# A change to a kernel

A Trainium2 kernel in Tile. Each change is traced through the code before it is run; then its result is given, and at the end why.

## The inputs

From the reference program:

~~~python
D_MODEL = 2048
BATCH = 1
SEQ = 256
DEPTH = 2
N_EVEN = (DEPTH + 1) // 2
N_ODD = DEPTH // 2
A_HEAD_DIM = 64
A_HEADS = D_MODEL // 128
A_KV_HEADS = A_HEADS // 8
A_WIDTH = A_HEADS * A_HEAD_DIM
A_KV_WIDTH = A_KV_HEADS * A_HEAD_DIM
WINDOW = 128
A_BLOCK = 128
ROPE_THETA = 10000.0
B_HEAD_DIM = 128
B_HEADS = (D_MODEL // 2) // B_HEAD_DIM
B_WIDTH = B_HEADS * B_HEAD_DIM
B_CHUNK = 16
LB_FLOOR = 1e-30
C_HEAD_DIM = 128
C_HEADS = D_MODEL // C_HEAD_DIM
C_WIDTH = C_HEADS * C_HEAD_DIM
C_BLOCK = 128
EVEN_SPLITS = [A_WIDTH, A_KV_WIDTH, A_KV_WIDTH, A_WIDTH, B_WIDTH, B_WIDTH, B_WIDTH, B_WIDTH]
EVEN_IN = sum(EVEN_SPLITS)
EVEN_MIX = A_WIDTH + B_WIDTH
ODD_IN = 4 * C_WIDTH
EPS = 1e-6
HEAD_DIM = 128
N_HEADS = D_MODEL // HEAD_DIM
BRANCH_WIDTH = N_HEADS * HEAD_DIM
DSWA_PATTERNS = ((128, 1), (512, 4), (2048, 16))
N_GROUPS = 3
DSWA_QBLOCK = 128
MOBA_BLOCK = 256
MOBA_TOPK = 3
MOBA_QCHUNK = 16
N_MIXERS = 2
N_A = (DEPTH + 1) // 2
N_B = DEPTH // 2
NEG = -1e30
def setup_inputs(seed=0):
    out = dict(first_inputs(seed))
    for name, value in second_inputs(seed + 1).items():
        if name != "x":
            out[name + "_2"] = value
    return out
def setup_inputs(seed=0):
    import zlib
    import numpy as np
    out = dict(_drawn_inputs(seed))
    spreads = {}
    factors = {'ln_even': 4.323,
     'q_norm_a': 8.0,
     'k_norm_a': 8.0,
     'sinks_a': 8.0,
     'g_norm_b': 6.285,
     'ln_odd': 5.235,
     'norm_w_2': 8.0,
     'mod_b_2': 5.685,
     'final_norm_w_2': 2.843}
    for name, (base, spread) in spreads.items():
        noise = np.random.default_rng([zlib.crc32(name.encode()), seed]).standard_normal(out[name].shape)
        drawn = base * np.exp(spread * noise) if base else spread * noise
        out[name] = __import__('jax').numpy.asarray(drawn.astype(out[name].dtype))
    for name, factor in factors.items():
        out[name] = (out[name] * factor).astype(out[name].dtype)
    return out
~~~

## The kernel

This version passes the check below. Parts that the changes do not touch are left out, as marked.

~~~python
from collections import deque
from contextlib import ExitStack
import numpy as np
import concourse.bass as bass
import concourse.tile as tile
from concourse import mybir
from concourse._compat import with_exitstack
F32 = mybir.dt.float32
F32R = mybir.dt.float32r
I32 = mybir.dt.int32
AF = mybir.ActivationFunctionType
ALU = mybir.AluOpType
AX = mybir.AxisListType
D = 2048
NT = 256
NKC = 16
EPS = 1e-6
NEG = -1e30
RAW_B, HI_B, LO_B = 7, 5, 4
PAGE_B, T2_B = 11, 11
WIDTH = {"E": 3, "O": 3, "D": 3, "M": 3}
C_ID, C_ONE, C_NONE, C_NU, C_LT, C_LE, C_LET, C_GTT, C_COS, C_SIN = (
    0, 128, 256, 384, 512, 640, 768, 896, 1024, 1088)
C_W = 1152
L_W = 1536
def _consts():
    i = np.arange(128)
    cp = np.zeros((128, C_W), np.float32)
    cp[:, C_ID:C_ID + 128] = np.eye(128)
    cp[:, C_ONE:C_ONE + 128] = 1.0
    cp[:, C_NONE:C_NONE + 128] = -1.0
    cp[:, C_NU:C_NU + 128] = -(i[:, None] > i[None, :]).astype(np.float32)
    cp[:, C_LT:C_LT + 128] = i[:, None] < i[None, :]
    cp[:, C_LE:C_LE + 128] = i[None, :] <= i[:, None]
    cp[:, C_LET:C_LET + 128] = i[:, None] <= i[None, :]
    cp[:, C_GTT:C_GTT + 128] = i[:, None] > i[None, :]
    half = 32
    inv = (1.0 / (np.float32(10000.0) ** (np.arange(half, dtype=np.float32) / np.float32(half))))
    ang = np.arange(NT, dtype=np.float32)[:, None] * inv.astype(np.float32)[None, :]
    cos = np.cos(ang).astype(np.float32).reshape(2, 128, half).transpose(1, 0, 2)
    sin = np.sin(ang).astype(np.float32).reshape(2, 128, half).transpose(1, 0, 2)
    cp[:, C_COS:C_COS + 64] = cos.reshape(128, 64)
    cp[:, C_SIN:C_SIN + 64] = sin.reshape(128, 64)
    ce = np.zeros((128, L_W), np.float32)
    for l in range(7):
        m = 1 << l
        same = (i[:, None] // (2 * m)) == (i[None, :] // (2 * m))
        ok = same & ((i[:, None] // m) % 2 == 0) & ((i[None, :] // m) % 2 == 1)
        ce[:, l * 128:(l + 1) * 128] = ok
    cd = np.zeros((128, L_W), np.float32)
    t = np.arange(NT)
    dist = t[:, None] - t[None, :]
    for g, ok in enumerate([(dist >= 0) & (dist <= 128), (dist >= 0) & (dist % 4 == 0),
                            (dist >= 0) & (dist % 16 == 0), dist >= 0]):
        dm = np.where(ok, dist, 1e33).astype(np.float32)
        cd[:, g * 384:g * 384 + 128] = dm[:128, :128]
        cd[:, g * 384 + 128:g * 384 + 384] = dm[128:, :]
    return cp, ce, cd
class Act:
    def __init__(self):
        self.hi = [None] * 4
        self.lo = [None] * 4
class Chunk:
    def __init__(self, w, c0, n, mode="x", bm=False, done=None, done_b=None, kind="in"):
        self.w, self.c0, self.n, self.mode, self.bm = w, c0, n, mode, bm
        self.done, self.done_b, self.kind = done, done_b, kind
        self.ps = None
        self.pieces = []
        self.started = set()
class Raw:
    def __init__(self, kind, src, k, n):
        self.kind, self.src, self.k, self.n = kind, src, k, n
        self.t = None
        self.left = 0
class Piece:
    def __init__(self, raw, k0, nk, n, kc0):
        self.raw, self.k0, self.nk, self.n, self.kc0 = raw, k0, nk, n, kc0
        self.hi = self.lo = None
class ModUnit:
    def __init__(self, raw, part, col, kg, j):
        self.raw, self.part, self.col, self.kg, self.j = raw, part, col, kg, j
@with_exitstack
def two_stacks_kernel(ctx: ExitStack, tc: tile.TileContext, A, out, layers="EODM"):
    nc = tc.nc
    V, S, G, PE = nc.vector, nc.scalar, nc.gpsimd, nc.tensor
    P = lambda **k: ctx.enter_context(tc.tile_pool(**k))
    p_c = P(name="c", bufs=1)
    p_act = P(name="act", bufs=12)
    p_raw = P(name="raw", bufs=RAW_B)
    p_hi = P(name="whi", bufs=HI_B)
    p_lo = P(name="wlo", bufs=LO_B)
    p_pg = P(name="pg", bufs=PAGE_B)
    p_t2 = P(name="t2", bufs=T2_B)
    p_sm = P(name="sm", bufs=40)
    p_ps = P(name="ps", bufs=2, space=bass.MemoryType.PSUM)
    p_pb = P(name="pb", bufs=4, space=bass.MemoryType.PSUM)
    p_dr = P(name="dr", bufs=1, space=bass.MemoryType.DRAM)
    def page(n="pg"):
        return p_pg.tile([128, 1024], F32, tag="pg", name=n)
    def t2(n="t2", dt=F32):
        return p_t2.tile([128, 512], dt, tag="t2", name=n)
    def sm(n="sm"):
        return p_sm.tile([128, 16], F32, tag="sm", name=n)
    def bank(n="bk"):
        return p_pb.tile([128, 512], F32, tag="b", name=n)
    def act32r(n):
        return p_act.tile([128, 4, 256], F32R, tag="a", name=n)
    def mm(o, l, r, start=True, stop=True, **k):
        PE.matmul(o, l, r, start=start, stop=stop, skip_group_check=True, **k)
    def tr(o, i):
        PE.transpose(o, i, ident)
    def act(o, i, f, **k):
        S.activation(o, i, f, **k)
    def tt(o, a, b, op):
        V.tensor_tensor(o, a, b, op=op)
    def ts(o, a, s1, s2, op0, op1=None):
        if op1 is None:
            V.tensor_scalar(o, a, s1, None, op0=op0)
        else:
            V.tensor_scalar(o, a, s1, s2, op0=op0, op1=op1)
    def stt(o, a, s, b, op0, op1):
        V.scalar_tensor_tensor(o, a, s, b, op0=op0, op1=op1)
    MUL, ADD, SUB, MAX, MIN = ALU.mult, ALU.add, ALU.subtract, ALU.max, ALU.min
    x = p_c.tile([128, 2, D], F32, name="x")
    cp = p_c.tile([128, C_W], F32, name="cp")
    mh = p_c.tile([128, 16], F32, name="mh")
    cs = p_c.tile([128, 16], F32, name="cs")
    x1 = p_c.tile([1, 128], F32, name="x1")
    cr = p_c.tile([128, 2], F32R, name="cr")
    ident = cp[:, C_ID:C_ID + 128]
    ones = cp[:, C_ONE:C_ONE + 128]
    pri, bg = deque(), deque()
    width = [2]
    def adv(g):
        try:
            next(g)
            return True
        except StopIteration:
            return False
    def pump(npri=1):
        for _ in range(npri):
            if pri and not adv(pri[0]):
                pri.popleft()
        for g in list(bg)[:width[0]]:
            if not adv(g):
                bg.remove(g)
    def flush_pri():
        while pri:
            if not adv(pri[0]):
                pri.popleft()
    def flush_until(cond, what):
        n = 0
        while not cond():
            pump()
            n += 1
            assert n < 4000, what
    units = deque()
    raws = deque()
    live_raw = [0]
    n_hi, n_lo = [0], [0]
    hi_ptr = deque()
    def dma_ahead(most=RAW_B):
        while raws and live_raw[0] < most:
            r = raws.popleft()
            r.t = p_raw.tile([128, 1024], F32, tag="r", name="raw")
            nc.sync.dma_start(r.t.rearrange("p (k n) -> p k n", n=r.n), r.src)
            live_raw[0] += 1
    def raw_done(r):
        r.left -= 1
        if r.left == 0:
            live_raw[0] -= 1
    def split_hi():
        while hi_ptr and n_hi[0] < HI_B and hi_ptr[0].raw.t is not None:
            p = hi_ptr.popleft()
            p.hi = p_hi.tile([128, 1024], F32R, tag="h", name="whi")
            act(p.hi, p.raw.t[:, p.k0 * p.n:(p.k0 + p.nk) * p.n], AF.Copy)
            n_hi[0] += 1
    def split_lo(maxmod=2):
        nm = 0
        while units:
            u = units[0]
            if u.raw.t is None:
                return
            if isinstance(u, ModUnit):
                if nm >= maxmod:
                    return
                nm += 1
                mod_unit(u)
            else:
                if n_lo[0] >= LO_B or u.hi is None:
                    return
                u.lo = p_lo.tile([128, 1024], F32R, tag="l", name="wlo")
                V.tensor_sub(u.lo, u.raw.t[:, u.k0 * u.n:(u.k0 + u.nk) * u.n], u.hi.bitcast(F32))
                n_lo[0] += 1
            units.popleft()
            raw_done(u.raw)
            dma_ahead()
    def ahead():
        split_hi()
        split_lo()
        dma_ahead()
        split_hi()
    def release(p):
        p.hi = p.lo = None
        n_hi[0] -= 1
        n_lo[0] -= 1
    mod_acc = {}
    mod_row = {}
    def mod_unit(u):
        key = (u.part, u.col)
        src = u.raw.t[:, u.j * 512:(u.j + 1) * 512]
        kc = u.kg * 2 + u.j
        if kc == 0:
            mod_acc[key] = t2("macc")
            ts(mod_acc[key], src, cs[:, 0:1], None, MUL)
        else:
            stt(mod_acc[key], src, cs[:, kc:kc + 1], mod_acc[key], MUL, ADD)
        if kc == NKC - 1:
            bg.appendleft(mod_fin(key))
    def mod_fin(key):
        (i, p), col = key
        acc = mod_acc.pop(key)
        c0 = p * D + col * 512
# ... lines 224 to 229 left out
        hi, lo = t2("mhi", F32R), t2("mlo", F32R)
# ... lines 231 to 236 left out
        bk = bank("mb")
# ... lines 238 to 243 left out
        if col == 0:
            mod_row[i, p] = p_dr.tile([D], F32, name=f"mod{i}{p}")
# ... lines 246 to 259 left out
    def silu_gen(ps, dst, after=None):
# ... lines 261 to 263 left out
        act(a, a, AF.Exp, scale=-1.0)
# ... lines 265 to 271 left out
        tt(a, a, ps, MUL)
        if after is not None:
            after()
    def silu2_gen(ps, dst):
        act(dst, ps, AF.Tanh, scale=0.5)
        yield
        stt(dst, dst, 1.0, ps, ADD, MUL)
    class Norm:
        def __init__(self, s_src, sh_src=None):
            self.s_src, self.sh_src = s_src, sh_src
            self.ss = None
            self.xs = [None] * 4
            self.sb = {}
            self.idx = [0, 0]
            self.h = {}
            self.r = {}
            self.sh = None
            self.ht = Act()
        def prefetch(self, c0, n):
            t = t2("sb")
            G.dma_start(t[:, 0:n], self.s_src()[c0:c0 + n].partition_broadcast(128))
            self.sb[c0] = t
        def load_shift(self):
            if self.sh_src is not None:
                self.sh = [page("sh"), page("sh")]
                for k in range(2):
                    G.dma_start(self.sh[k], self.sh_src()[k * 1024:(k + 1) * 1024].partition_broadcast(128))
        def chunk(self, c0, n, bs, last=True):
            if self.ss is None:
                self.ss = sm("ss")
                V.memset(self.ss, 0.0)
            q = c0 // 512
            if self.xs[q] is None:
                self.xs[q] = p_act.tile([128, 2, 512], F32, tag="a", name="xs")
            o = c0 - q * 512
            for b in bs:
                j = t2("junk")
                act(j[:, 0:n], x[:, b, c0:c0 + n], AF.Square,
                    accum_out=self.ss[:, b * 8 + self.idx[b]:b * 8 + self.idx[b] + 1])
                self.idx[b] += 1
            sb = self.sb[c0]
            if len(bs) == 2:
                tt(self.xs[q][:, :, o:o + n], x[:, :, c0:c0 + n],
                   sb[:, None, 0:n].to_broadcast([128, 2, n]), MUL)
            else:
                b = bs[0]
                tt(self.xs[q][:, b, o:o + n], x[:, b, c0:c0 + n], sb[:, 0:n], MUL)
        def rstd(self, b):
            r = sm("rstd")
            V.tensor_reduce(r[:, 0:1], self.ss[:, b * 8:b * 8 + 8], axis=AX.X, op=ADD)
            ts(r[:, 0:1], r[:, 0:1], 1.0 / D, EPS, MUL, ADD)
            G.tensor_tensor(r[:, 1:2], r[:, 0:1], mh[:, 0:1], op=ALU.pow)
            self.r[b] = r[:, 1:2]
        def hq(self, b):
            self.h[b] = [page("h"), page("h")]
            for q in range(4):
                o = self.h[b][q // 2][:, (q % 2) * 512:(q % 2) * 512 + 512]
                if self.sh is not None:
                    stt(o, self.xs[q][:, b, :], self.r[b],
                        self.sh[q // 2][:, (q % 2) * 512:(q % 2) * 512 + 512], MUL, ADD)
                else:
                    ts(o, self.xs[q][:, b, :], self.r[b], None, MUL)
        def T(self, b, q, ht):
            if ht.hi[q] is None:
                ht.hi[q] = act32r("hhi")
                ht.lo[q] = act32r("hlo")
            src = self.h[b][q // 2]
            bk = bank("hT")
            for j in range(4):
                c = (q % 2) * 512 + j * 128
                tr(bk[:, j * 128:(j + 1) * 128], src[:, c:c + 128])
            bv = bk.rearrange("p (k t) -> p k t", k=4)
            hi = ht.hi[q][:, :, b * 128:(b + 1) * 128]
            act(hi, bv, AF.Copy)
            V.tensor_sub(ht.lo[q][:, :, b * 128:(b + 1) * 128], bv, hi.bitcast(F32))
    yt = [Act()]
    def yT_gen(pg, q, gate=None):
        Y = yt[0]
        yield
        while gate is not None and not gate():
            yield
        yield
        yv = pg.rearrange("p (b f) -> p b f", b=2)
        Y.hi[q] = hi = act32r("yhi")
        lo = act32r("ylo")
        for k2 in range(2):
            bk = bank("yT")
# ... lines 359 to 366 left out
        Y.lo[q] = lo
    def yS_gen(pg, q, gate=None):
        Y = yt[0]
        yield
        while gate is not None and not gate():
            yield
        Y.hi[q] = hi = act32r("yhi")
        lo = act32r("ylo")
        src = pg.rearrange("p (k t) -> p k t", k=4)
        act(hi, src, AF.Copy)
        yield
        V.tensor_sub(lo, src, hi.bitcast(F32))
        Y.lo[q] = lo
    def v3(ps):
        return ps.rearrange("p (b f) -> p b f", b=2)
    def ev_T(ps, scale, dst):
        t = page("qkT")
        act(t, ps, AF.Copy, scale=scale)
        dst.append(t.rearrange("p (h t) -> p h t", h=4))
        yield
    def ev_copy(ps, dst):
        t = page("v")
        act(t, ps, AF.Copy)
        dst.append(t.rearrange("p (b f) -> p b f", b=2))
        yield
    def then(gen, f):
        yield from gen
        f()
    def ev_silu(ps, dst, view):
        t = page("sg")
        yield from silu_gen(ps, t)
        dst.append(t.rearrange(view, h=4))
    def ev_silu2(ps, dst, view):
        t = page("sg")
        yield from silu2_gen(ps, t)
        dst.append(view(t))
    def layer_E():
        cl = p_c.tile([128, L_W], F32, tag="cl", name="cl")
        W = A["w_in_even"][0]
        tb = t2("ropetab")
        ms = p_t2.tile([128, 512], F32, tag="t2", name="emisc")
# ... lines 408 to 420 left out
        def load():
            nc.sync.dma_start(cl, A["const_e"])
            G.dma_start(qw, A["q_norm_a"][0].partition_broadcast(128))
            G.dma_start(kw, A["k_norm_a"][0].partition_broadcast(128))
            G.dma_start(sinkb, A["sinks_a"][0].partition_broadcast(128))
            G.dma_start(gn, A["g_norm_b"][0].partition_broadcast(128))
            G.dma_start(lbt, A["lower_bounds"][0].rearrange("(h p) -> p h", p=128))
# ... lines 428 to 450 left out
        st = {}
        def rope(src, H, tab, outp):
            Ct, St = tab
            n = H * 64
# ... lines 455 to 519 left out
        def ev_g(ps, c):
            t = page("ag")
            yield from silu_gen(ps, t)
            while st["ny", c] < 4:
                yield
            y = st.pop(("y", c)).rearrange("p b f -> p (b f)")
            tt(y, y, t, MUL)
            bg.appendleft(yT_gen(y, c, gate=late))
# ... lines 528 to 611 left out
        def ev_bq(ps, hf):
            t = page("bq")
            yield from silu_gen(ps, t)
            st["bq", hf] = t
            bg.append(levels(hf))
        def ev_bi(ps, hf):
            t = page("bi")
            act(t, ps, AF.Copy)
            st["bi", hf] = t.rearrange("p (b f) -> p b f", b=2)
            yield
        def ev_bg(ps, hf):
            t = page("bg")
            yield from silu_gen(ps, t)
            t4 = t.rearrange("p (g d) -> p g d", d=128)
            tt(t4, t4, gn[:, None, :].to_broadcast([128, 8, 128]), MUL)
            st["bg", hf] = t.rearrange("p (b f) -> p b f", b=2)
        def levels(hf):
# ... lines 629 to 644 left out
            def expo(l):
                m = 1 << l
                E = page("E")
                act(vw(E, m)[:, :, 1, :], vw(Pp, m)[:, :, 1, :], AF.Exp)
                act(vw(E, m)[:, :, 0, :], vw(Sp, m)[:, :, 0, :], AF.Exp)
                return E
            def factors(l, E):
                m = 1 << l
                vE, vP, vS = vw(E, m), vw(Pp, m), vw(Sp, m)
                if l < 7:
                    nb = 512 // m
                    tt(vS[:, :, 0, :], vS[:, :, 0, :], vP[:, :, 1, m - 1:m].to_broadcast([128, nb, m]), ADD)
                    tt(vP[:, :, 1, :], vP[:, :, 1, :], vP[:, :, 0, m - 1:m].to_broadcast([128, nb, m]), ADD)
                tt(vE[:, :, 1, :], vE[:, :, 1, :], vw(q, m)[:, :, 1, :], MUL)
                tt(vE[:, :, 0, :], vE[:, :, 0, :], vw(k, m)[:, :, 0, :], MUL)
# ... lines 660 to 675 left out
            E = expo(0)
# ... lines 677 to 679 left out
            for l in range(1, 8):
# ... lines 681 to 684 left out
                E = En
# ... lines 686 to 726 left out
        c = lambda c0, n, f, mode="x", bm=False: ch.append(Chunk(W, c0, n, mode, bm, done=f))
        c(1024, 256, lambda ps: pri.append(ev_kv(ps)), bm=True)
        for k in range(2):
            c(3328 + 512 * k, 512, lambda ps, k=k: pri.append(ev_f(ps, k)), "w")
# ... lines 731 to 735 left out
        for k in range(2):
            c(1280 + 512 * k, 512, lambda ps, k=k: pri.append(ev_g(ps, k)))
        return ch, load
    def layer_O():
        W = A["w_in_odd"][0]
        def head(st, h):
            qT, kT, v, sg, y = st["q"][0], st["k"][0], st["v"][0], st["g"], st["y"]
            z = bank("z")
            mm(z[:, 0:256], kT[:, h, 0:128], qT[:, h, :])
            mm(z[:, 256:384], kT[:, h, 128:256], qT[:, h, 128:256])
            a = t2("oa")[:, 0:384]
            z = z[:, 0:384]
            act(a, z, AF.Abs)
            act(a, a, AF.Exp, scale=-1.0)
            act(a, a, AF.Ln, bias=1.0)
            yield
            nl = t2("onl")[:, 0:384]
            ls = t2("ols")[:, 0:384]
            stt(nl, z, 0.0, a, MAX, ADD)
            stt(ls, z, 0.0, a, MIN, SUB)
            dg = lambda t: t.rearrange("p (a b) -> p a b", b=128)[:, 0:3:2, :]
            lt = cp[:, None, C_LT:C_LT + 128].to_broadcast([128, 2, 128])
            tt(dg(nl), dg(nl), lt, MUL)
            yield
            yield
            rc = bank("rc")
            nu, no = cp[:, C_NU:C_NU + 128], cp[:, C_NONE:C_NONE + 128]
            mm(rc[:, 0:256], nu, nl[:, 0:256], stop=False)
            mm(rc[:, 128:256], no, nl[:, 256:384], start=False)
            mm(rc[:, 256:384], nu, nl[:, 256:384], start=False)
            tt(ls, ls, rc[:, 0:384], ADD)
            act(ls, ls, AF.Exp)
            yield
            tt(dg(ls), dg(ls), lt, MUL)
            yield
            yield
            while not st["g"]:
                yield
            o = bank("oO")
            vh = lambda b: v[:, b, h * 128:(h + 1) * 128]
            mm(o[:, 0:256], vh(0), ls[:, 0:256], stop=False)
            mm(o[:, 128:256], vh(1), ls[:, 256:384], start=False)
            tt(y[:, h, :], o[:, 0:256], st["g"][0][:, h, :], MUL)
            st["n"] += 1
            if st["n"] == 4:
                bg.appendleft(yS_gen(st["yp"], st["i"], gate=late if st["i"] >= 2 else None))
                st.clear()
            yield
        def start(st):
            st["yp"] = page("yO")
            st["y"] = st["yp"].rearrange("p (h t) -> p h t", h=4)
            for h in range(4):
                bg.append(head(st, h))
        ch = []
        for g in range(4):
# ... lines 791 to 795 left out
            add512(ch, W, 6144 + g * 512, False, lambda ps, st=st: pri.append(ev_silu(ps, st["g"], "p (h t) -> p h t")),
                   "w")
        return ch, None
    def add512(ch, W, c0, first, f, mode="x"):
        if not first:
            ch.append(Chunk(W, c0, 512, mode, False, done=f))
            return
        ch.append(Chunk(W, c0, 256, "x", True, done=lambda ps: None))
        a = ch[-1]
        ch.append(Chunk(W, c0 + 256, 256, "x", False, done=f))
        ch[-1].join = a
    def layer_DM(which):
        W = A["a_w_in_2"][0] if which == "D" else A["b_w_in_2"][0]
        NG = 3 if which == "D" else 1
        view = lambda a: a.rearrange("p (b f) -> p b f", b=2) if NG == 3 else a.rearrange("p (h t) -> p h t", h=4)
        cl_h = []
        def setup():
            if which == "D" or "D" not in layers:
                t = p_c.tile([128, L_W], F32, tag="cl", name="cld")
                nc.sync.dma_start(t, A["const_d"])
                cl_h.append(t)
                dm_const[:] = [t]
            else:
                cl_h.append(dm_const[0])
        def head(st, tri, g, h):
            hg = st["i"] * 4 + h
            slope = float(2.0 ** (-8.0 * (hg + 1) / 16))
            qT, kT, v = tri["q"][0], tri["k"][0], tri["v"][0]
            dm = cl_h[0][:, (g if which == "D" else 3) * 384:(g if which == "D" else 3) * 384 + 384]
            sp = bank("s")
            mm(sp[:, 0:128], qT[:, h, 0:128], kT[:, h, 0:128])
            mm(sp[:, 128:384], qT[:, h, 128:256], kT[:, h, :])
            s = t2("sD")
            stt(s[:, 0:384], dm, -slope, sp[:, 0:384], MUL, ADD)
            yield
            m = sm("mD")
            V.tensor_reduce(m[:, 0:1], s[:, 0:128], axis=AX.X, op=MAX, negate=True)
            V.tensor_reduce(m[:, 1:2], s[:, 128:384], axis=AX.X, op=MAX, negate=True)
            if g > 0:
                mo = st["m", h]
                tt(m[:, 0:2], m[:, 0:2], mo[:, 0:2], MIN)
                tt(m[:, 4:6], m[:, 0:2], mo[:, 0:2], SUB)
                act(m[:, 4:6], m[:, 4:6], AF.Exp)
            act(s[:, 0:128], s[:, 0:128], AF.Exp, bias=m[:, 0:1], accum_out=m[:, 2:3])
            act(s[:, 128:384], s[:, 128:384], AF.Exp, bias=m[:, 1:2], accum_out=m[:, 3:4])
            yield
            yield
            if g > 0:
                tt(mo[:, 2:4], mo[:, 2:4], m[:, 4:6], MUL)
                tt(m[:, 2:4], m[:, 2:4], mo[:, 2:4], ADD)
            if NG == 1:
                ts(m[:, 6:8], m[:, 2:4], 2.0, None, MUL)
                V.reciprocal(m[:, 8:10], m[:, 6:8])
                ts(s[:, 0:128], s[:, 0:128], m[:, 8:9], None, MUL)
                ts(s[:, 128:384], s[:, 128:384], m[:, 9:10], None, MUL)
                yield
                yield
            pb = bank("pT")
            for k in range(3):
                tr(pb[:, k * 128:(k + 1) * 128], s[:, k * 128:(k + 1) * 128])
            pT = t2("pTD")
            act(pT[:, 0:384], pb[:, 0:384], AF.Copy)
            yield
# ... lines 859 to 902 left out
        def start(st, tri, g):
            if g == 0:
                st["yp"] = page("yD")
                st["o"] = view(st["yp"])
            for h in range(4):
                bg.append(head(st, tri, g, h))
# ... lines 909 to 926 left out
    def late():
        return late_flag[0]
    def out_chunks(w, gate, nxt):
        ch = []
        for c0, n in ((0, 512), (512, 512), (1024, 512), (1536, 256), (1792, 256)):
            bm = c0 == 1792
            def evac(ps, bs, c0=c0, n=n, bm=bm):
                pv = v3(ps)[:, :, 0:n]
                gb = gates.pop(c0) if gate is not None and bs[-1] == 1 else gates.get(c0)
# ... lines 936 to 952 left out
                if not bm:
                    yield
                nxt.chunk(c0, n, bs)
                if bm:
                    nxt.rstd(bs[0])
                    if final[0]:
                        store(nxt, bs[0])
                    else:
                        nxt.hq(bs[0])
            k = Chunk(w, c0, n, "x", bm, kind="out")
            k.evac = evac
            if bm:
                def done_b(ps, b, evac=evac):
                    flush_pri()
                    for _ in evac(ps, [b]):
                        pass
# ... lines 969 to 971 left out
                k.done = lambda ps, evac=evac: pri.append(evac(ps, [0, 1]))
            ch.append(k)
        return ch
    final = [False]
    gates = {}
    def store(nn, b):
        ov = out[0].rearrange("(b p) f -> p b f", p=128)
        for q in range(4):
            o = t2("fo")
            ts(o, nn.xs[q][:, b, :], nn.r[b], None, MUL)
            nc.sync.dma_start(ov[:, b, q * 512:(q + 1) * 512], o)
    korder = {"E": (2, 3, 0, 1), "O": (0, 1, 2, 3), "D": (0, 1, 2, 3), "M": (0, 1, 2, 3)}
    def make_pieces(c, order=(0, 1, 2, 3)):
        wv = c.w.rearrange("(k p) n -> p k n", p=128)
        rk = 2 if c.n == 512 else 4
        for q in order:
            for r0 in range(q * 4, q * 4 + 4, rk):
                r = Raw("w", wv[:, r0:r0 + rk, c.c0:c.c0 + c.n], rk, c.n)
                r.left = 1
                c.pieces.append(Piece(r, 0, rk, c.n, r0))
        c.k_first, c.k_last = c.pieces[0].kc0, c.pieces[-1].kc0 + c.pieces[-1].nk - 1
        return c.pieces
    lay = {"E": layer_E, "O": layer_O, "D": lambda: layer_DM("D"), "M": lambda: layer_DM("M")}
    row = lambda k: (lambda: mod_row[k])
    norm_of = {
        "E": lambda: Norm(lambda: A["ln_even"][0]),
        "O": lambda: Norm(lambda: A["ln_odd"][0]),
        "D": lambda: Norm(row((0, 1)), row((0, 0))),
# ... lines 1000 to 1005 left out
    with tc.manual_schedule():
        S.preload_act_table_set("natural_log_exp_and_others")
        V.memset(mh, -0.5)
        xv = A["x"][0].rearrange("(b p) f -> p b f", p=128)
        def load_x(b):
            for k in range(2):
                nc.sync.dma_start(x[:, b, k * 1024:(k + 1) * 1024], xv[:, b, k * 1024:(k + 1) * 1024])
        plans = []
        norms = [norm_of[l]() for l in layers] + [norm_of["F"]()]
        for li, l in enumerate(layers):
# ... lines 1016 to 1025 left out
            for j, p in enumerate(ws):
                seq.append(p)
                while k < len(mu) and w0 + k * (w1 - w0) / len(mu) <= j:
                    seq.append(mu[k])
                    k += 1
# ... lines 1031 to 1033 left out
            for u in seq:
                units.append(u)
                if isinstance(u, Piece):
                    hi_ptr.append(u)
                if id(u.raw) not in seen:
                    seen.add(id(u.raw))
                    raws.append(u.raw)
        def silu_c():
            G.dma_start(cs, A["c_2"][0].rearrange("(p k) -> p k", k=16))
            yield
            e1, e2 = sm("c1"), sm("c2")
            act(e1, cs, AF.Abs)
            act(e1, e1, AF.Exp, scale=-1.0)
            act(e1, e1, AF.Ln, bias=1.0)
            yield
            stt(e2, cs, 0.0, e1, MIN, SUB)
            act(e2, e2, AF.Exp)
            yield
            tt(cs, cs, e2, MUL)
        norm = norms[0]
        lnr = [page("lnr"), page("lnr")]
        for k in range(2):
            S.dma_start(lnr[k][0:1, :], norm.s_src()[k * 1024:(k + 1) * 1024].unsqueeze(0))
        V.memset(x1, 1.0)
        load_x(0)
        nc.sync.dma_start(cp, A["const_p"])
        dma_ahead(4)
        load_x(1)
        dma_ahead()
        act(cr, cp[:, C_ONE:C_ONE + 2], AF.Copy)
        lnp = p_ps.tile([128, 1024], F32, tag="m", name="lnb")
        for q in range(4):
            bk = lnp[:, q * 512:(q + 1) * 512] if q < 2 else bank("lnb")
            norm.sb[q * 512] = bk
            mm(bk, x1, lnr[q // 2][0:1, (q % 2) * 512:(q % 2) * 512 + 512])
        del lnr, bk, lnp
        def norm_x(b):
            for c0 in range(0, D, 512):
                norm.chunk(c0, 512, [b])
            norm.rstd(b)
            norm.hq(b)
        norm_x(0)
        def mm_step(c, p, bs, act_, kcs=None):
            flush_until(lambda: (split_hi(), split_lo(), dma_ahead(), p.lo is not None)[-1], "split")
            if c.ps is None:
                while len(pri) > 1 and getattr(c, "join", None) is None:
                    pump()
                c.ps = c.join.ps if getattr(c, "join", None) is not None else \
                    p_ps.tile([128, 1024], F32, tag="m", name="ps")
                c.off = 256 if getattr(c, "join", None) is not None else 0
            hi = p.hi.rearrange("p (k n) -> p k n", n=p.n)
            lo = p.lo.rearrange("p (k n) -> p k n", n=p.n)
            for k in range(p.nk):
                kc = p.kc0 + k
                ah, al = act_.hi[kc // 4][:, kc % 4, :], act_.lo[kc // 4][:, kc % 4, :]
                if c.mode == "x":
                    pv = c.ps.rearrange("p (b f) -> p b f", b=2)
                    for b in bs:
                        o = pv[:, b, c.off:c.off + c.n]
                        w = slice(b * 128, (b + 1) * 128)
                        st_ = kc == c.k_first
                        mm(o, ah[:, w], hi[:, k, :], start=st_, stop=False)
                        mm(o, ah[:, w], lo[:, k, :], start=False, stop=False)
                        mm(o, al[:, w], hi[:, k, :], start=False, stop=kc == c.k_last)
                else:
                    pv = c.ps.rearrange("p (f t) -> p f t", f=4)
                    for f in range(4):
                        w = slice(f * 128, (f + 1) * 128)
                        st_ = kc == c.k_first and f % 2 == 0
                        mm(pv[:, f, :], hi[:, k, w], ah, start=st_, stop=False)
                        mm(pv[:, f, :], hi[:, k, w], al, start=False, stop=False)
                        mm(pv[:, f, :], lo[:, k, w], ah, start=False, stop=kc == c.k_last)
        for li, (l, ch, setup, oc, po) in enumerate(plans):
            norm, nxt = norms[li], norms[li + 1]
            width[0] = WIDTH[l]
            yt[0] = Act()
            late_flag[0] = False
            if setup is not None:
                setup()
            for ci, c in enumerate(ch):
                if ci == len(ch) - 1:
                    width[0] = 4
                if c.bm:
                    ht = norm.ht
                    if li == 0:
                        for q in range(3):
                            norm.T(0, q, ht)
                            ahead()
                        norm_x(1)
                        norm.sb.clear()
                    hooks = {(0, 0): [(0, 3)], (0, 3): [(1, 0)], (1, 0): [(1, 1)], (1, 1): [(1, 2)], (1, 2): [(1, 3)]}
                    for b in range(2):
                        for j, p in enumerate(c.pieces):
                            for tb_, tq in hooks.get((b, j), []):
                                norm.T(tb_, tq, ht)
                            mm_step(c, p, [b], ht)
                            if b == 1:
                                release(p)
                            pump()
                            ahead()
                    norm.h.clear()
                    norm.sh = None
                    norm.xs = None
                else:
                    for j, p in enumerate(c.pieces):
                        mm_step(c, p, [0, 1], ht)
                        release(p)
                        if ci == len(ch) - 1:
                            q = p.kc0 // 4
                            if p.kc0 + p.nk == (q + 1) * 4:
                                ht.hi[q] = ht.lo[q] = None
                                if q == 1:
                                    late_flag[0] = True
                        pump()
                        ahead()
                c.done(c.ps)
                if li == 0 and ci == 0:
                    bg.append(silu_c())
                c.ps = None if getattr(ch[min(ci + 1, len(ch) - 1)], "join", None) is not c else c.ps
            for c in ch:
                c.ps = None
# ... lines 1155 to 1157 left out
            def prefetch(c):
                if gate_of[l] is not None:
                    t = t2("gate")
                    G.dma_start(t[:, 0:c.n], mod_row[gate_of[l]][c.c0:c.c0 + c.n].partition_broadcast(128))
                    gates[c.c0] = t
                nxt.prefetch(c.c0, c.n)
            def need(q):
                flush_until(lambda: yt[0].lo[q] is not None, f"y{q}")
            def run(c, ps_, bs=(0, 1), rel=True):
                for p in ps_:
                    need(p.kc0 // 4)
                    mm_step(c, p, bs, yt[0])
                    if rel:
                        release(p)
                    pump()
                    ahead()
# ... lines 1174 to 1184 left out
            prefetch(oc[3])
            flush_until(lambda: not bg, "bg")
            run(oc[2], po[2])
            oc[2].done(oc[2].ps)
            oc[2].ps = None
            prefetch(oc[4])
            nxt.load_shift()
            run(oc[3], po[3])
            oc[3].done(oc[3].ps)
            oc[3].ps = None
            run(oc[4], po[4], [0], rel=False)
            oc[4].done_b(oc[4].ps, 0)
            for q in range(4):
                run(oc[4], po[4][q:q + 1], [1])
                yq = korder[l][q]
                yt[0].hi[yq] = yt[0].lo[yq] = None
                if q > 0 and not final[0]:
                    nxt.T(0, q - 1, nxt.ht)
            oc[4].done_b(oc[4].ps, 1)
            oc[4].ps = None
            nxt.sb.clear()
            gates.clear()
_INS = ['x', 'ln_even', 'w_in_even', 'q_norm_a', 'k_norm_a', 'sinks_a', 'lower_bounds', 'g_norm_b', 'w_out_even',
        'ln_odd', 'w_in_odd', 'w_out_odd', 'c_2', 'norm_w_2', 'mod_w_2', 'mod_b_2', 'a_w_in_2', 'a_w_out_2',
        'b_w_in_2', 'b_w_out_2', 'final_norm_w_2']
def kernel(**inputs):
    import concourse.bacc as _bacc
    import concourse.tile as _tile
    from concourse import mybir as _mybir
    from concourse.bass_utils import run_bass_kernel_spmd as _run
    nc = _bacc.Bacc("TRN2", target_bir_lowering=False, num_devices=1)
    arrays, aps = {}, {}
    src = {n: np.ascontiguousarray(inputs[n]) for n in _INS}
    src["const_p"], src["const_e"], src["const_d"] = _consts()
    for name, a in src.items():
        arrays[f"in_{name}_dram"] = a
        aps[name] = nc.dram_tensor(f"in_{name}_dram", a.shape, _mybir.dt.from_np(a.dtype), kind="ExternalInput").ap()
    o = nc.dram_tensor("out_0_dram", (1, NT, D), F32, kind="ExternalOutput").ap()
    with _tile.TileContext(nc) as tc:
        two_stacks_kernel(tc, aps, o)
    r = _run(nc, [arrays], core_ids=[0])
    return r.results[0]["out_0_dram"]
~~~

## The check

Each version is built for the chip and then run in the instruction-level simulator with its race detector on. The run must end, and the outputs must be finite and agree with the reference within bounds. A version can fail by a data race, a semaphore race, a deadlock, NaN or inf, wrong values, a read of memory that it has not written, or a refusal by the build. The simulator fills memory that was never written with NaN and refuses most reads of bytes that still belong to an earlier tile. Tile gives a tile its slot at its first write; tiles of one tag take their slots in the order in which the code first writes them, while other ready work may be reordered; a deadlock over slots is found when the kernel is built. The race detector takes semaphore waits and drains, with what follows from them, as order. Queue order serves between TensorE's matmuls and transposes, except in the row-tile case below; on another engine it does not order a compute instruction's write after an earlier compute instruction's read, whatever the distance. It also counts as data races, when nothing orders them, two engines on one PSUM bank and 32-partition quadrant, reads included; two matmuls from different row tiles of one tiling mode into one bank and quadrant; and two Pool instructions in which different Q7 cores both read or both write the same 16 partitions, the cores being counted from each operand's start partition. A wait on an engine's compute instruction covers its earlier compute instructions. Most reads of SBUF or PSUM bytes last written under another tensor's name are refused, padding included.

## Change 1, to the kernel above

~~~diff
--- before.py
+++ after.py
@@ -17,19 +17,16 @@
 EPS = 1e-6
 NEG = -1e30
 RAW_B, HI_B, LO_B = 7, 5, 4
-PAGE_B, T2_B = 11, 11
+PAGE_B, T2_B = 11, 13
 WIDTH = {"E": 3, "O": 3, "D": 3, "M": 3}
-C_ID, C_ONE, C_NONE, C_NU, C_LT, C_LE, C_LET, C_GTT, C_COS, C_SIN = (
-    0, 128, 256, 384, 512, 640, 768, 896, 1024, 1088)
-C_W = 1152
-L_W = 1536
+C_ID, C_ONE, C_GTT, C_LT, C_LE, C_LET, C_COS, C_SIN = 0, 128, 256, 384, 512, 640, 768, 832
+C_W = 896
+L_W = 1024
 def _consts():
     i = np.arange(128)
     cp = np.zeros((128, C_W), np.float32)
     cp[:, C_ID:C_ID + 128] = np.eye(128)
     cp[:, C_ONE:C_ONE + 128] = 1.0
-    cp[:, C_NONE:C_NONE + 128] = -1.0
-    cp[:, C_NU:C_NU + 128] = -(i[:, None] > i[None, :]).astype(np.float32)
     cp[:, C_LT:C_LT + 128] = i[:, None] < i[None, :]
     cp[:, C_LE:C_LE + 128] = i[None, :] <= i[:, None]
     cp[:, C_LET:C_LET + 128] = i[:, None] <= i[None, :]
@@ -53,8 +50,7 @@
     for g, ok in enumerate([(dist >= 0) & (dist <= 128), (dist >= 0) & (dist % 4 == 0),
                             (dist >= 0) & (dist % 16 == 0), dist >= 0]):
         dm = np.where(ok, dist, 1e33).astype(np.float32)
-        cd[:, g * 384:g * 384 + 128] = dm[:128, :128]
-        cd[:, g * 384 + 128:g * 384 + 384] = dm[128:, :]
+        cd[:, g * 256:g * 256 + 256] = dm[128:, :]
     return cp, ce, cd
 class Act:
     def __init__(self):
@@ -91,7 +87,7 @@
     p_lo = P(name="wlo", bufs=LO_B)
     p_pg = P(name="pg", bufs=PAGE_B)
     p_t2 = P(name="t2", bufs=T2_B)
-    p_sm = P(name="sm", bufs=40)
+    p_sm = P(name="sm", bufs=16)
     p_ps = P(name="ps", bufs=2, space=bass.MemoryType.PSUM)
     p_pb = P(name="pb", bufs=4, space=bass.MemoryType.PSUM)
     p_dr = P(name="dr", bufs=1, space=bass.MemoryType.DRAM)
@@ -125,10 +121,9 @@
     cp = p_c.tile([128, C_W], F32, name="cp")
     mh = p_c.tile([128, 16], F32, name="mh")
     cs = p_c.tile([128, 16], F32, name="cs")
-    x1 = p_c.tile([1, 128], F32, name="x1")
-    cr = p_c.tile([128, 2], F32R, name="cr")
+    lnT = p_c.tile([128, NKC], F32, name="lnT")
+    cr = p_c.tile([128, 256], F32R, name="cr")
     ident = cp[:, C_ID:C_ID + 128]
-    ones = cp[:, C_ONE:C_ONE + 128]
     pri, bg = deque(), deque()
     width = [2]
     def adv(g):
@@ -169,8 +164,8 @@
         r.left -= 1
         if r.left == 0:
             live_raw[0] -= 1
-    def split_hi():
-        while hi_ptr and n_hi[0] < HI_B and hi_ptr[0].raw.t is not None:
+    def split_hi(most=HI_B):
+        while hi_ptr and n_hi[0] < most and hi_ptr[0].raw.t is not None:
             p = hi_ptr.popleft()
             p.hi = p_hi.tile([128, 1024], F32R, tag="h", name="whi")
             act(p.hi, p.raw.t[:, p.k0 * p.n:(p.k0 + p.nk) * p.n], AF.Copy)
@@ -296,19 +291,21 @@
                 self.sh = [page("sh"), page("sh")]
                 for k in range(2):
                     G.dma_start(self.sh[k], self.sh_src()[k * 1024:(k + 1) * 1024].partition_broadcast(128))
-        def chunk(self, c0, n, bs, last=True):
+        def squares(self, b, c0, n):
             if self.ss is None:
                 self.ss = sm("ss")
                 V.memset(self.ss, 0.0)
+            j = t2("junk")
+            act(j[:, 0:n], x[:, b, c0:c0 + n], AF.Square,
+                accum_out=self.ss[:, b * 8 + self.idx[b]:b * 8 + self.idx[b] + 1])
+            self.idx[b] += 1
+        def chunk(self, c0, n, bs, last=True):
             q = c0 // 512
             if self.xs[q] is None:
                 self.xs[q] = p_act.tile([128, 2, 512], F32, tag="a", name="xs")
             o = c0 - q * 512
             for b in bs:
-                j = t2("junk")
-                act(j[:, 0:n], x[:, b, c0:c0 + n], AF.Square,
-                    accum_out=self.ss[:, b * 8 + self.idx[b]:b * 8 + self.idx[b] + 1])
-                self.idx[b] += 1
+                self.squares(b, c0, n)
             sb = self.sb[c0]
             if len(bs) == 2:
                 tt(self.xs[q][:, :, o:o + n], x[:, :, c0:c0 + n],
@@ -326,7 +323,11 @@
             self.h[b] = [page("h"), page("h")]
             for q in range(4):
                 o = self.h[b][q // 2][:, (q % 2) * 512:(q % 2) * 512 + 512]
-                if self.sh is not None:
+                if (self.sh is None and q % 2 == 1) or (self.sh is not None and q >= 2):
+                    act(o, self.xs[q][:, b, :], AF.Copy, scale=self.r[b])
+                    if self.sh is not None:
+                        G.tensor_tensor(o, o, self.sh[q // 2][:, (q % 2) * 512:(q % 2) * 512 + 512], op=ADD)
+                elif self.sh is not None:
                     stt(o, self.xs[q][:, b, :], self.r[b],
                         self.sh[q // 2][:, (q % 2) * 512:(q % 2) * 512 + 512], MUL, ADD)
                 else:
@@ -749,21 +750,28 @@
             act(a, a, AF.Exp, scale=-1.0)
             act(a, a, AF.Ln, bias=1.0)
             yield
-            nl = t2("onl")[:, 0:384]
             ls = t2("ols")[:, 0:384]
-            stt(nl, z, 0.0, a, MAX, ADD)
             stt(ls, z, 0.0, a, MIN, SUB)
+            stt(a, z, 0.0, a, MAX, ADD)
             dg = lambda t: t.rearrange("p (a b) -> p a b", b=128)[:, 0:3:2, :]
             lt = cp[:, None, C_LT:C_LT + 128].to_broadcast([128, 2, 128])
-            tt(dg(nl), dg(nl), lt, MUL)
-            yield
+            tt(dg(a), dg(a), lt, MUL)
+            del z
+            yield
+            nh = t2("onh", F32R)[:, 0:384]
+            act(nh, a, AF.Copy)
+            yield
+            nl = t2("onl", F32R)[:, 0:384]
+            V.tensor_sub(nl, a, nh.bitcast(F32))
+            del a
             yield
             rc = bank("rc")
-            nu, no = cp[:, C_NU:C_NU + 128], cp[:, C_NONE:C_NONE + 128]
-            mm(rc[:, 0:256], nu, nl[:, 0:256], stop=False)
-            mm(rc[:, 128:256], no, nl[:, 256:384], start=False)
-            mm(rc[:, 256:384], nu, nl[:, 256:384], start=False)
-            tt(ls, ls, rc[:, 0:384], ADD)
+            on, up = cr[:, 0:128], cr[:, 128:256]
+            mm(rc[:, 0:384], up, nh, stop=False)
+            mm(rc[:, 0:384], up, nl, start=False, stop=False)
+            mm(rc[:, 128:256], on, nh[:, 256:384], start=False, stop=False)
+            mm(rc[:, 128:256], on, nl[:, 256:384], start=False)
+            tt(ls, ls, rc[:, 0:384], SUB)
             act(ls, ls, AF.Exp)
             yield
             tt(dg(ls), dg(ls), lt, MUL)
@@ -821,12 +829,14 @@
             hg = st["i"] * 4 + h
             slope = float(2.0 ** (-8.0 * (hg + 1) / 16))
             qT, kT, v = tri["q"][0], tri["k"][0], tri["v"][0]
-            dm = cl_h[0][:, (g if which == "D" else 3) * 384:(g if which == "D" else 3) * 384 + 384]
+            g_ = g if which == "D" else 3
+            dm = cl_h[0][:, g_ * 256:g_ * 256 + 256]
             sp = bank("s")
             mm(sp[:, 0:128], qT[:, h, 0:128], kT[:, h, 0:128])
             mm(sp[:, 128:384], qT[:, h, 128:256], kT[:, h, :])
             s = t2("sD")
-            stt(s[:, 0:384], dm, -slope, sp[:, 0:384], MUL, ADD)
+            stt(s[:, 0:128], dm[:, 128:256], -slope, sp[:, 0:128], MUL, ADD)
+            stt(s[:, 128:384], dm, -slope, sp[:, 128:384], MUL, ADD)
             yield
             m = sm("mD")
             V.tensor_reduce(m[:, 0:1], s[:, 0:128], axis=AX.X, op=MAX, negate=True)
@@ -978,7 +988,10 @@
         ov = out[0].rearrange("(b p) f -> p b f", p=128)
         for q in range(4):
             o = t2("fo")
-            ts(o, nn.xs[q][:, b, :], nn.r[b], None, MUL)
+            if q % 2:
+                act(o, nn.xs[q][:, b, :], AF.Copy, scale=nn.r[b])
+            else:
+                ts(o, nn.xs[q][:, b, :], nn.r[b], None, MUL)
             nc.sync.dma_start(ov[:, b, q * 512:(q + 1) * 512], o)
     korder = {"E": (2, 3, 0, 1), "O": (0, 1, 2, 3), "D": (0, 1, 2, 3), "M": (0, 1, 2, 3)}
     def make_pieces(c, order=(0, 1, 2, 3)):
@@ -1051,28 +1064,36 @@
             yield
             tt(cs, cs, e2, MUL)
         norm = norms[0]
-        lnr = [page("lnr"), page("lnr")]
-        for k in range(2):
-            S.dma_start(lnr[k][0:1, :], norm.s_src()[k * 1024:(k + 1) * 1024].unsqueeze(0))
-        V.memset(x1, 1.0)
         load_x(0)
-        nc.sync.dma_start(cp, A["const_p"])
+        nc.sync.dma_start(cp[:, 0:128], A["const_p"][:, 0:128])
+        nc.sync.dma_start(lnT, A["ln_first_t"])
+        dma_ahead(2)
+        load_x(1)
         dma_ahead(4)
-        load_x(1)
+        nc.sync.dma_start(cp[:, 128:C_W], A["const_p"][:, 128:C_W])
         dma_ahead()
-        act(cr, cp[:, C_ONE:C_ONE + 2], AF.Copy)
-        lnp = p_ps.tile([128, 1024], F32, tag="m", name="lnb")
-        for q in range(4):
-            bk = lnp[:, q * 512:(q + 1) * 512] if q < 2 else bank("lnb")
-            norm.sb[q * 512] = bk
-            mm(bk, x1, lnr[q // 2][0:1, (q % 2) * 512:(q % 2) * 512 + 512])
-        del lnr, bk, lnp
         def norm_x(b):
             for c0 in range(0, D, 512):
-                norm.chunk(c0, 512, [b])
+                norm.squares(b, c0, 512)
             norm.rstd(b)
-            norm.hq(b)
-        norm_x(0)
+            d = t2("diag")[:, 0:128]
+            ts(d, ident, norm.r[b], None, MUL)
+            return d
+        def first_T(b, q, ht, d):
+            if ht.hi[q] is None:
+                ht.hi[q] = act32r("hhi")
+                ht.lo[q] = act32r("hlo")
+            w = slice(b * 128, (b + 1) * 128)
+            bk = bank("hT")
+            for j in range(4):
+                c = q * 512 + j * 128
+                mm(bk[:, j * 128:(j + 1) * 128], x[:, b, c:c + 128], d)
+            for j in range(4):
+                act(ht.hi[q][:, j, w], bk[:, j * 128:(j + 1) * 128], AF.Copy, scale=lnT[:, q * 4 + j:q * 4 + j + 1])
+            for j in range(4):
+                stt(ht.lo[q][:, j, w], bk[:, j * 128:(j + 1) * 128], lnT[:, q * 4 + j:q * 4 + j + 1],
+                    ht.hi[q][:, j, w].bitcast(F32), MUL, SUB)
+        dg0 = norm_x(0)
         def mm_step(c, p, bs, act_, kcs=None):
             flush_until(lambda: (split_hi(), split_lo(), dma_ahead(), p.lo is not None)[-1], "split")
             if c.ps is None:
@@ -1115,17 +1136,23 @@
                     width[0] = 4
                 if c.bm:
                     ht = norm.ht
+                    T = norm.T
+                    hooks = {(0, 3): [(1, 0)], (1, 0): [(1, 1)], (1, 1): [(1, 2)], (1, 2): [(1, 3)]}
                     if li == 0:
+                        hooks = {(0, 0): [(0, 3)], (0, 1): [(1, 0)], (0, 2): [(1, 1)], (0, 3): [(1, 2)], (1, 0): [(1, 3)]}
+                        ds = [dg0, None]
+                        T = lambda b, q, ht: first_T(b, q, ht, ds[b])
                         for q in range(3):
-                            norm.T(0, q, ht)
-                            ahead()
-                        norm_x(1)
-                        norm.sb.clear()
-                    hooks = {(0, 0): [(0, 3)], (0, 3): [(1, 0)], (1, 0): [(1, 1)], (1, 1): [(1, 2)], (1, 2): [(1, 3)]}
+                            T(0, q, ht)
+                            split_hi(q + 1)
+                            split_lo()
+                            if q == 1:
+                                ds[1] = norm_x(1)
+                        act(cr, cp[:, C_ONE:C_ONE + 256], AF.Copy)
                     for b in range(2):
                         for j, p in enumerate(c.pieces):
                             for tb_, tq in hooks.get((b, j), []):
-                                norm.T(tb_, tq, ht)
+                                T(tb_, tq, ht)
                             mm_step(c, p, [b], ht)
                             if b == 1:
                                 release(p)
@@ -1200,6 +1227,8 @@
                 yt[0].hi[yq] = yt[0].lo[yq] = None
                 if q > 0 and not final[0]:
                     nxt.T(0, q - 1, nxt.ht)
+            if not final[0]:
+                nxt.T(0, 3, nxt.ht)
             oc[4].done_b(oc[4].ps, 1)
             oc[4].ps = None
             nxt.sb.clear()
@@ -1216,6 +1245,7 @@
     arrays, aps = {}, {}
     src = {n: np.ascontiguousarray(inputs[n]) for n in _INS}
     src["const_p"], src["const_e"], src["const_d"] = _consts()
+    src["ln_first_t"] = np.ascontiguousarray(src["ln_even"][0].reshape(NKC, 128).T)
     for name, a in src.items():
         arrays[f"in_{name}_dram"] = a
         aps[name] = nc.dram_tensor(f"in_{name}_dram", a.shape, _mybir.dt.from_np(a.dtype), kind="ExternalInput").ap()
~~~

### Trace

1. Hunks in order.
- `T2_B` goes from 11 to 13.
- The constant map is repacked: `C_NONE` and `C_NU` go, `C_W` 896, `L_W` 1024.
- `cd` keeps 256 columns per mask.
- `sm` goes from 40 to 16 slots.
- `x1` goes, `lnT` [128,16] comes, `cr` grows to [128,256], `ones` goes.
- `split_hi` takes a limit.
- `squares` is split out of `chunk`.
- `hq` gives part of its work to ScalarE and Pool.
- `layer_O.head` splits its operand into F32R `nh` and `nl`.
- `layer_DM.head` reads `dm` in two pieces.
- `store` alternates engines.
- The start uses split loads, a diagonal matmul and `first_T`.
- Hooks change, and `nxt.T(0, 3, ...)` is added at a layer's end.
- The host builds `ln_first_t`.

2. Constant columns. Cos and sin take 64 columns each: 768..831 and 832..895, ending at `C_W = 896`. The E masks need 7*128 = 896 columns of 1024. The D masks need 4*256 = 1024. All fit. Unseen lines of `levels`, `rope` or `mod_fin` could name a removed constant, `ones`, or `cr` whole; they are left out, so nothing is concluded there.

3. Distances. Old columns 0..127 were `dm[:128,:128]`, now replaced by `dm[:, 128:256]` of rows 128..255. Row 128+p and column 128+c have distance p-c, the same as row p and column c, and every mask depends on distance alone. For `which == "M"`, `g_ = 3` gives columns 768..1023. Both `stt` calls together cover `s[:, 0:384]`. The values are equal.

4. Space in bytes per partition.
- Constants: x 16384, cp 3584, mh, cs and lnT 192, cr 1024, cl 4096: 25280.
- act 49152, raw 28672, whi 20480, wlo 16384, pg 45056, t2 26624, sm 1024.
- The total is 212672, against about 212,800.
- The former total is 212672 - 4096 + 2048 + 1024 + 1536 + 512 - 64 - 1016 = 212616. Growth is 56 bytes, less if the 8-byte `cr` was padded.
The printed tiles leave about 150 bytes.

5. Startup matmul. `mm(bk[...], x[:, b, c:c + 128], d)` computes x.T times a diagonal of rstd, so out[f,t] = x[t,f]*r[t]. `d` is written by `ts(d, ident, norm.r[b], ...)`, and `ident` comes from the first cp DMA, columns 0..127. `lnT[p, k]` is ln[k*128+p] from `reshape(NKC, 128).T`; `first_T` uses k = q*4+j for features c = q*512+j*128. They match. The four matmuls of a bank each start a group on disjoint columns and nothing accumulates later, so clearing the bits keeps the data. ScalarE then VectorE read that bank; Tile orders same-bank pairs.

6. Is everything defined when `mm_step` needs it at layer 0? T(0,0), T(0,1) and T(0,2) come before piece 0, and the (0,0) hook gives T(0,3). For b=1, hooks (0,1), (0,2), (0,3) and (1,0) give T(1,0) to T(1,3). T(1,3) comes before piece (1,0), while only piece (1,3) reads it. `ds[1]` is set at q == 1, ahead of the first T(1,·). In `squares`, idx reaches 4 per half of `ss`, and the rest is zero from the memset.

7. `cr` moved later. Its readers are `layer_O.head` and perhaps `mod_fin`, which run only from `bg` through `pump`. Between startup and `act(cr, ...)` only `split_hi`, `split_lo` and `dma_ahead` run, none of which pumps. So the write precedes any reader. It copies columns 128..383: ones, then GTT.

8. O head algebra. Before: rc = -(i>j)·nl with -1·nl for the cross block, and `ls + rc`. Now `up` = +(i>j), `on` = +1, and `SUB`. The first matmul opens columns 0..383, the second adds to them, and the third and fourth add the cross term into 128..255. The `a` update in place comes after `ls` has read the old `a`. `nh` is rounded by the ScalarE write and `nl` by the VectorE write, hi plus lo, so precision holds. 0/1 stationaries are exact.

9. t2 slots. `dg0` and `ds` stay referenced to the end, so if slots follow references, two tiles stay taken: 13 - 2 = 11, as before. A head held a, nl and ls; now it holds at most a, ls, nh and nl around one `V.tensor_sub`, then three after `del a`. The fourth exists only within one step of one generator. Counted by references, steady need is unchanged, with a short peak of one more. The peak delays nothing permanently unless all other slots are held; the passing count for that is hidden behind `silu_gen` and `mod_fin`.

10. Does `sm` = 16 suffice? Each Norm keeps `ss` and two rstd tiles on `self`, so under release by reference three per norm persist.
- In D: 9 held, 4 of `st["m", h]`, plus up to 3 new `m` at width 3: 16.
- At width 4 in the last chunk: 9 + 4 + 4 = 17, if all four later-group heads hold both.
- In M: 12 + 4 = 16.
Where a head stores or drops `m` is left out, and a release after the last accessor would free the norm tiles far earlier. This is a possible deadlock that the printed lines do not fix.

11. act slots at the added `nxt.T(0, 3, ...)`: four `xs`, six hi/lo for q 0..2, and yt entries all set to None in the loop. Two more make 12 of 12. Its source `h[0]` was built by `done_b(…, 0)`. The next layer dropping the (0,0) hook therefore misses nothing. `done_b(…, 1)` takes no new act tile, since `xs[3]` exists.

12. `hq` on Pool: `G.tensor_tensor(o, o, sh, op=ADD)` works on SBUF only, from partition 0, with semaphores from Tile across ScalarE and Pool. `act(..., AF.Copy, scale=self.r[b])` takes a [128,1] pointer scale, a legal form. `store` does the same into a fresh `fo`. q = 1, 3 without shift and q = 2, 3 with shift take the ScalarE branch of `hq`.

13. The cp load is split, and later readers of columns 128..895 wait on the second DMA through Tile. `dma_ahead(2)` and `dma_ahead(4)` only limit the raw count. `split_hi(q + 1)` caps n_hi at 3, and `split_lo` then follows. No cycle appears.

14. Weighing. Values, layout, ordering and the act count close on printed lines. The riskiest new access is the diagonal matmul reading `x` with `d`, closed by `ts(d, ident, norm.r[b], None, MUL)`. What remains is slot pressure in `sm`, exactly at its bound by one way of counting, and space within about 150 bytes. A pass is expected; a slot deadlock at build is the likeliest alternative.

Verdict before the run: it passes the check (chance of passing: 66 in 100).

### Result

The version passed the check.

## Why change 1 passed

A near version deadlocked:

~~~text
DeadlockException: Deadlock detected!
Tile mhi_5189 (needed by I-5236, InstActivation from kernel.py::113) is waiting for a slot of tag 't2' of pool 't2' (bufs=11); all of that tag's slots are held by macc_4708, macc_5159, mnw_5187, mrow_5185, oa_5132, oa_5139, oa_5146, ols_5192, ols_5198, onl_5191, onl_5197.
Tile raw_5245 (needed by I-5246, InstDMACopy from kernel.py::166) is waiting for a slot of tag 'r' of pool 'raw' (bufs=7); all of that tag's slots are held by raw_5065, raw_5068, raw_5101, raw_5154, raw_5157, raw_5207, raw_5210.
If the tiles on a line above must be live at the same time, raise bufs= for their tag or give some of them another tag.
[cut]
~~~

From that version to this one (the hunks that bear on the fault; 14 others are left out):

~~~diff
--- before.py
+++ after.py
@@ -18,10 +18,9 @@
 NEG = -1e30
 RAW_B, HI_B, LO_B = 7, 5, 4
-PAGE_B, T2_B = 11, 11
+PAGE_B, T2_B = 11, 13
 WIDTH = {"E": 3, "O": 3, "D": 3, "M": 3}
-C_ID, C_ONE, C_NONE, C_NU, C_LT, C_LE, C_LET, C_GTT, C_COS, C_SIN = (
-    0, 128, 256, 384, 512, 640, 768, 896, 1024, 1088)
-C_W = 1152
-L_W = 1536
+C_ID, C_ONE, C_GTT, C_LT, C_LE, C_LET, C_COS, C_SIN = 0, 128, 256, 384, 512, 640, 768, 832
+C_W = 896
+L_W = 1024
 def _consts():
     i = np.arange(128)
@@ -750,24 +751,26 @@
             act(a, a, AF.Ln, bias=1.0)
             yield
-            nl = t2("onl")[:, 0:384]
             ls = t2("ols")[:, 0:384]
-            stt(nl, z, 0.0, a, MAX, ADD)
             stt(ls, z, 0.0, a, MIN, SUB)
+            stt(a, z, 0.0, a, MAX, ADD)
             dg = lambda t: t.rearrange("p (a b) -> p a b", b=128)[:, 0:3:2, :]
             lt = cp[:, None, C_LT:C_LT + 128].to_broadcast([128, 2, 128])
-            tt(dg(nl), dg(nl), lt, MUL)
-            nh = a.bitcast(F32R)
-            act(nh, nl, AF.Copy)
-            yield
-            nf, nl = nl, t2("onh", F32R)[:, 0:384]
-            V.tensor_sub(nl, nf, nh.bitcast(F32))
+            tt(dg(a), dg(a), lt, MUL)
+            del z
+            yield
+            nh = t2("onh", F32R)[:, 0:384]
+            act(nh, a, AF.Copy)
+            yield
+            nl = t2("onl", F32R)[:, 0:384]
+            V.tensor_sub(nl, a, nh.bitcast(F32))
+            del a
             yield
             rc = bank("rc")
-            nu, no = cp[:, C_NU:C_NU + 128].bitcast(F32R), cp[:, C_NONE:C_NONE + 128].bitcast(F32R)
-            mm(rc[:, 0:384], nu, nh, stop=False)
-            mm(rc[:, 0:384], nu, nl, start=False, stop=False)
-            mm(rc[:, 128:256], no, nh[:, 256:384], start=False, stop=False)
-            mm(rc[:, 128:256], no, nl[:, 256:384], start=False)
-            tt(ls, ls, rc[:, 0:384], ADD)
+            on, up = cr[:, 0:128], cr[:, 128:256]
+            mm(rc[:, 0:384], up, nh, stop=False)
+            mm(rc[:, 0:384], up, nl, start=False, stop=False)
+            mm(rc[:, 128:256], on, nh[:, 256:384], start=False, stop=False)
+            mm(rc[:, 128:256], on, nl[:, 256:384], start=False)
+            tt(ls, ls, rc[:, 0:384], SUB)
             act(ls, ls, AF.Exp)
             yield
~~~

The tight place is tag `t2` in `layer_O.head`. The near version kept `a` alive as `nh = a.bitcast(F32R)`, kept the old product as `nf`, and took a further tile `t2("onh", F32R)`. That is four tiles per head at the `V.tensor_sub`, with `bufs=11`.

Its message shows two heads holding `oa`, `ols` and `onl`, a third holding `oa`, plus two `macc`, `mnw` and `mrow`: 6 + 1 + 4 = 11. `mhi_5189` needs a twelfth. That Tile reports a deadlock when all slots stay held comes from the message. Which later step closes the cycle is not printed.

This version writes the product in place, `stt(a, z, 0.0, a, MAX, ADD)`, so after that step a head holds `a` and `ls`. The same moment would need 2 + 2 + 1 + 4 = 9 slots (not run as such). `nh` comes a step later, `nl` after another, and as `V.tensor_sub` is the last to read `a`, the count then falls back to three. `T2_B` is 13. Even if `dg0` and `ds` kept both `diag` tiles, 9 + 2 = 11 leaves room for `mhi` and `mlo`.

The kernel before the change has three tiles per head, no `onh`, and passed with 11. Whether the in-place write or the two slots alone would suffice was not run.

On a chip. No chip run of this version is shown, and a pass in the simulator leaves that open.

The trace in hindsight. The forecast was right. Step 9 decided it: it counted three steady tiles per head, a peak of four, and `del a`, but left the total open behind `mod_fin`. It missed that the in-place write lowers the early count from three to two.

Step 7 is false in "only `split_hi`, `split_lo` and `dma_ahead` run": `setup()`, `T` and `norm_x(1)` run there too. No printed one pumps.

Step 4 recounts to 212672 and 212616 bytes. The result settles its space doubt, step 9's slot doubt and step 10's possible 17 tiles against 16 slots of `sm`. Steps 2, 9 and 10 rested on left-out lines, and steps 9 and 10 also on an assumed release by reference.

To carry over. When a generator that runs interleaved with others gains a split operand, count the tiles of the shared tag that each live copy holds, each up to its last access, at every yield and at the peak within a step, add the other generators' tiles, and check that in-place writes and early last accesses keep the sum within `bufs`.
